# Transformer with gMLP, mixture of experts, attention variants and feed-forward layers

A Trainium2 kernel in Tile, and a series of changes to it. Each change is traced through the code, then its result is given.

The kernel keeps 256 rows of width 1024 in two resident tiles `x` and passes them through a gMLP layer, mixture-of-experts layers, several attention forms and feed-forward layers. Weights arrive by DMA from the SP queue into a ring of slots; for `proj_rows` and `acc_units`, `split` turns each tile into a high part on ScalarE and a remainder on VectorE, and TensorE adds three products per chunk in PSUM. In attention, `attend` interleaves projections with generators, one per pair of heads or, in `diff`, one per head, which `stages` advances between projections; `ready` holds back the value products until `v` exists. Each phase opens its SBUF and PSUM pools with fixed slot counts per tag. Recorded tile accesses supply the semaphores between engines, and `issue_after` adds ordering edges on one engine.

## The inputs

The reference program's inputs, by name, type and shape:

~~~text
x: float32 [1, 256, 1024]
c: float32 [1, 1024]
ada_w: float32 [2, 1024, 6144]
ada_b: float32 [2, 6144]
norm_mix: float32 [2, 1024]
norm_ffn: float32 [2, 1024]
a_w_in: float32 [1, 1024, 4096]
a_b_in: float32 [1, 4096]
a_ln_g: float32 [1, 2048]
a_ln_b: float32 [1, 2048]
a_w_s: float32 [1, 8, 128, 128]
a_b_s: float32 [1, 8, 128]
a_w_out: float32 [1, 2048, 1024]
kv_norm: float32 [1024]
kv_ada_w: float32 [1024, 2048]
kv_ada_b: float32 [2048]
kv_w_k: float32 [1024, 1024]
kv_w_v: float32 [1024, 1024]
b_w_q: float32 [1, 1024, 1024]
b_w_o: float32 [1, 1024, 1024]
moe_router: float32 [2, 1024, 64]
moe_bias: float32 [2, 64]
moe_w_gate: float32 [2, 64, 1024, 256]
moe_w_up: float32 [2, 64, 1024, 256]
moe_w_down: float32 [2, 64, 256, 1024]
sh_w_gate: float32 [2, 1024, 256]
sh_w_up: float32 [2, 1024, 256]
sh_w_down: float32 [2, 256, 1024]
final_norm: float32 [1024]
positions_2: int32 [1, 256]
norm_gains_2: float32 [4, 4, 1024]
a_w_in_2: float32 [2, 1024, 3072]
a_w_out_2: float32 [2, 1024, 1024]
a_lambda_2: float32 [2, 4, 64]
a_subln_2: float32 [2, 128]
b_w_in_2: float32 [1, 1024, 3072]
b_w_out_2: float32 [1, 1024, 1024]
c_w_in_2: float32 [1, 1024, 1280]
c_w_out_2: float32 [1, 1024, 1024]
c_sinks_2: float32 [1, 16]
ffn_w_gate_2: float32 [4, 1024, 2816]
ffn_w_up_2: float32 [4, 1024, 2816]
ffn_w_down_2: float32 [4, 2816, 1024]
~~~

## The kernel

This version passes the check below. Parts that the changes do not touch are left out, as marked.

~~~python
import math
from contextlib import ExitStack, nullcontext
import concourse.bass as bass
import concourse.tile as tile
from concourse import mybir
from numpy import float32 as np_f32
F32 = mybir.dt.float32
F32R = mybir.dt.float32r
BF16 = mybir.dt.bfloat16
I32 = mybir.dt.int32
AF = mybir.ActivationFunctionType
OP = mybir.AluOpType
AX = mybir.AxisListType
D = 1024
S = 256
NE = 64
RMS_EPS = 1e-6
LN_EPS = 1e-5
NEG = -1e30
RINGN = 3
ORDER = [('k', 0, 0), ('q', 0, 0), ('v', 0, 1), ('k', 1, 2), ('q', 1, 2), ('v', 1, 2)]
MORDER = [('k', 0, 0), ('q', 0, 0), ('v', 0, 1), ('k', 1, 2), ('q', 1, 2), ('v', 1, 2)]
WSTEPS = 2
R2 = 7
GMLP_TAGS = dict(z8=2, wT=1, uu=2, h4=4, ob=16, kx=4, gr=1, n2=5, j=1, a1=2, ar=1, hw=3, lw=3)
MOBA_TAGS = dict(qz=2, h4=8, ob=8, kx=3, v=2, gr=1, n2=4, ro=2, sm=2, pt=4, j=1, a1=4, ar=1, hw=3, lw=3)
TAGS2 = dict(qz=2, h4=4, ob=8, kx=3, v=2, gr=1, n2=4, ro=2, sm=2, pt=3, j=1, a1=4, hw=4, lw=4)
MOE_TAGS = dict(a8=1, xg=2, x8=2, kx=4, gr=1, n2=4, a1=6, r2=R2, vv=3, ar=1, j=1)
BANKS1 = dict(A=3, B=2, C=2, E=1)
BANKS2 = dict(A=4, B=2, C=2)
BANKSX = dict(G=2, X=2, C=1, Y=2, E=1)
DENSE = 2
CLASSES = [(128, 10), (64, 20), (32, 32)]
CAPS = [S] * DENSE + [c for c, n in CLASSES for _ in range(n)]
def place_order():
    out = [((r + 0.5) / DENSE, 0, ("full", r)) for r in range(DENSE)]
    r = DENSE
    for c, n in CLASSES:
        m = 128 // c
        out += [((j + 0.5) * m / n, m, ("part", r + m * j, c)) for j in range(n // m)]
        r += n
    return [x for _, _, x in sorted(out)]
class Net:
    def __init__(self, ctx, tc, ins, out, taps=None, upto=None):
        self.tc, self.nc, self.i, self.out = tc, tc.nc, ins, out
        self.upto = upto
        e = ctx.enter_context
        self.cst = e(tc.tile_pool(name="cst", bufs=1))
        self.ring = e(tc.tile_pool(name="ring", bufs=RINGN))
        self.sm = e(tc.tile_pool(name="sm", bufs=34))
        self.colp = e(tc.tile_pool(name="colp", bufs=14))
        self.stack = ExitStack()
        ctx.callback(self.stack.close)
    def phase(self, tags, banks, small=False):
        self.stack.close()
        self.ps = self.stack.enter_context(self.tc.tile_pool(name="ps", bufs=1, space=bass.MemoryType.PSUM,
                                                             reuse_waits="tile"))
        self.banks = banks
        self.pp = self.stack.enter_context(self.tc.tile_pool(name="pp", bufs=1, reuse_waits="tile"))
        self.rp = self.stack.enter_context(self.tc.tile_pool(name="rp", bufs=1, reuse_waits="tile")) if small else None
        self.tags = tags
        self.nload = 0
    def T(self, tag, shape, dt=F32):
        return self.pp.tile([128] + list(shape), dt, name=tag, tag=tag, bufs=self.tags[tag])
    def ts(self, n, p=128, dt=F32):
        return self.sm.tile([p, n], dt, name="sm", tag="sm", padded_shape=[128, 8])
    def col(self):
        return self.colp.tile([128, 8], F32, name="col", tag="col")
    def pw(self, tag, shape=(512,)):
        return self.ps.tile([128] + list(shape), F32, name=tag, tag=tag, bufs=self.banks[tag])
    def consts(self):
        nc, c = self.nc, self.cst
        it = self.T("a1", [128], I32)
        nc.gpsimd.iota(it, pattern=[[1, 128]], base=0, channel_multiplier=-1)
        self.ident = c.tile([128, 128], F32, name="ident")
        nc.vector.tensor_scalar(self.ident, it, 0.0, None, op0=OP.is_equal)
        self.gt = c.tile([128, 128], F32, name="gt")
        nc.vector.tensor_scalar(self.gt, it, 0.0, None, op0=OP.is_gt)
        self.le = c.tile([128, 128], F32, name="le")
        nc.vector.tensor_scalar(self.le, it, 0.0, None, op0=OP.is_le)
        self.ones = c.tile([128, 128], F32, name="ones")
        nc.vector.memset(self.ones, 1.0)
        self.sel = c.tile([128, 128], F32, name="sel")
# ... lines 84 to 86 left out
        self.io = c.tile([128, S], F32, name="io")
        nc.gpsimd.iota(self.io, pattern=[[1, S]], base=0, channel_multiplier=0,
                       allow_small_or_imprecise_dtypes=True)
        self.pio = c.tile([128, 2], F32, name="pio")
        nc.gpsimd.iota(self.pio, pattern=[[128, 2]], base=0, channel_multiplier=1,
                       allow_small_or_imprecise_dtypes=True)
        self.mhalf = c.tile([128, 2], F32, name="mhalf")
        nc.vector.memset(self.mhalf, -0.5)
    def load(self, srcs, shape):
        srcs = srcs if isinstance(srcs, list) else [srcs]
        r = self.tags.get("r2", 0)
        n = RINGN + r
        self.nload += 1
        if (self.nload * r) // n > (self.nload - 1) * r // n:
            t = self.T("r2", shape)
        else:
            t = self.ring.tile([128] + list(shape), F32, name="w", tag="w")
        for j, src in enumerate(srcs):
            self.nc.sync.dma_start(t if len(srcs) == 1 else t[:, j], src)
        return t
    def parts(self, f, h, l):
        self.nc.scalar.copy(h, f)
        self.nc.vector.tensor_sub(l, f, h.bitcast(F32))
    def split(self, w):
        h = self.T("hw", list(w.shape[1:]), F32R)
        l = self.T("lw", list(w.shape[1:]), F32R)
        n = w.shape[1] // min(2, w.shape[1])
        for a in range(0, w.shape[1], n):
            self.parts(w[:, a:a + n], h[:, a:a + n], l[:, a:a + n])
        return h, l
    def colload(self, src):
        t = self.col()
        self.nc.gpsimd.dma_start(t, src.rearrange("(p k) -> p k", k=8))
        return t
    def bc(self, src, n):
        return bass.AP(tensor=src.tensor, offset=src.offset, ap=[[0, 128], [1, n]])
    def row(self, tag, src, n):
        t = self.T(tag, [n])
        self.nc.gpsimd.dma_start(t, self.bc(src, n))
        return t
    def rstd(self, srcs, n, eps):
        nc = self.nc
        ss = self.ts(len(srcs))
        for j, s in enumerate(srcs):
            junk = self.T("j", [s.shape[1]], BF16)
            nc.scalar.activation(junk, s, AF.Square, scale=1.0 / math.sqrt(n), accum_out=ss[:, j:j + 1])
        r, a = self.ts(1), self.ts(1)
# ... lines 134 to 139 left out
    def norm_row(self, x):
        r = self.rstd([x], D, RMS_EPS)
        xn = self.T("kx", [D])
        self.nc.vector.tensor_scalar(xn, x, r, None, op0=OP.mult)
        return xn
    def rows_to(self, xn, mods, f):
        nc = self.nc
        for q in range(2):
            p = self.pw("C", (4, 128))
            for j in range(4):
                nc.tensor.transpose(p[:, j], xn[:, bass.ds(4 * q + j, 128, step=8)], self.ident)
            ks = slice(4 * q, 4 * q + 4)
            for n, (g, sh) in enumerate(mods):
                o = f(n, ks)
# ... lines 154 to 157 left out
    def to_T(self, xn, *mods):
        h = [(self.T("h4", [8, 128], F32R), self.T("h4", [8, 128], F32R)) for _ in mods]
        for n, ks, f in self.rows_to(xn, mods, lambda n, ks: self.T("n2", [4, 128])):
            self.parts(f, h[n][0][:, ks], h[n][1][:, ks])
        return h
    def to_full(self, xn, g, sh):
        hf = self.T("a8", [8, S])
        for t in range(2):
            for _ in self.rows_to(xn[t], [(g, sh)], lambda n, ks: hf[:, ks, 128 * t:128 * t + 128]):
                pass
        return hf
    def mm3(self, out, wa, xa, start, stop):
        nc = self.nc
        nc.tensor.matmul(out, wa[0], xa[0], start=start, stop=False)
        nc.tensor.matmul(out, wa[0], xa[1], start=False, stop=False)
        nc.tensor.matmul(out, wa[1], xa[0], start=False, stop=stop)
    def units_of(self, w, c0, n):
        wv = w.rearrange("(p k) n -> p k n", k=8)
        kn = 2048 // n
        return [self.load(wv[:, kn * j:kn * j + kn, c0:c0 + n], [kn, n]) for j in range(8 // kn)]
    def proj_rows(self, h, units, n, tag="A"):
        ws = [self.split(u) for u in units]
        kn = 8 // len(units)
        ps = [self.pw(tag), self.pw(tag)]
        for t in range(2):
            for k in range(8):
                hw, lw = ws[k // kn]
                if len(hw.shape) == 4:
                    wk = hw[:, :, k % kn, :], lw[:, :, k % kn, :]
                    o = ps[t][:, 0:n].rearrange("p (a b) -> p a b", a=2)
                else:
                    wk = hw[:, k % kn, :], lw[:, k % kn, :]
                    o = ps[t][:, 0:n]
                self.mm3(o, (h[t][0][:, k], h[t][1][:, k]), wk, k == 0, k == 7)
        return ps
    def out_unit(self, w, u):
        return self.load(w.rearrange("(m p) n -> p m n", p=128)[:, 2 * u:2 * u + 2], [2, D])
    def acc_units(self, accs, items, first, last, hold=None):
        nc = self.nc
        items = [(a, self.split(u)) for a, u in items]
        ins = None
        for t in range(2):
            tk = slice(t * 128, t * 128 + 128)
            for n, (a, w) in enumerate(items):
                with self.tc.issue_after(ins) if t and n == hold else nullcontext():
                    for m in range(2):
                        st = first and n == 0 and m == 0
                        sp = last and n == len(items) - 1 and m == 1
                        for (x, y, s0, s1) in ((0, 0, st, False), (0, 1, False, False), (1, 0, False, sp)):
                            for half in range(2):
                                ins = nc.tensor.matmul(accs[t][half], a[m][x][:, tk],
                                                       w[y][:, m, half * 512:half * 512 + 512], start=s0, stop=s1).ins
    def accs(self):
        return [[self.pw("A"), self.pw("A")], [self.pw("A"), self.pw("E" if "E" in self.banks else "A")]]
    def ada_init(self):
        nc = self.nc
        cc = self.col()
        nc.scalar.dma_start(cc, self.i["c"][0].rearrange("(p k) -> p k", k=8))
        sc = self.col()
        nc.scalar.activation(sc, cc, AF.Silu)
        self.crep = self.cst.tile([128, 8, 32], F32, name="crep")
        nc.vector.tensor_copy(self.crep, sc[:, :, None].to_broadcast([128, 8, 32]))
    def ada_steps(self, w, b, n, kind, res):
        nc = self.nc
        st = {}
        def unit(half, j):
# ... lines 224 to 243 left out
            if kind == "col":
                hp = slice(64 * half, 64 * half + 64)
                for k in range(8):
                    nc.tensor.matmul(q[hp, k:k + 1], row[:, bass.ds(k, 64, step=8)], self.sel[:, 0:1],
                                     start=True, stop=True)
                nc.vector.tensor_add(res["v"][hp], q[hp, 0:8], st["b"][hp])
            else:
                cs = slice(half * 512, half * 512 + 512)
                nc.vector.tensor_add(row[0:1], row[0:1], st["b"][0:1, cs])
                nc.tensor.matmul(q, self.sel, row, start=True, stop=True)
                nc.scalar.copy(res["v"][:, cs], q)
        return [lambda h=h, j=j: unit(h, j) for h in range(2) for j in range(2)]
    def gain(self, g, sc):
        r = self.col()
        self.nc.vector.scalar_tensor_tensor(r, sc, 1.0, g, op0=OP.add, op1=OP.mult)
        return r
    def mix_weights(self):
        nc, i = self.nc, self.i
        self.wT = self.T("wT", [8, 128])
        self.bs = self.cst.tile([128, 8], F32, name="bs")
# ... lines 264 to 278 left out
    def gmlp(self, h, fill):
# ... lines 280 to 282 left out
        st = self.sm.tile([128, 2, 4, 6], F32, name="bst", tag="bst", bufs=1)
# ... lines 284 to 340 left out
    def add_gated(self, accs, g, t):
        nc = self.nc
        for half in range(2):
            cs = slice(512 * half, 512 * half + 512)
            y = self.T("n2", [512])
            nc.vector.tensor_mul(y, accs[t][half], g[:, cs])
            nc.vector.tensor_add(self.x[t][:, cs], self.x[t][:, cs], y)
# ... lines 348 to 365 left out
    def route(self, hf, li):
# ... lines 367 to 371 left out
        eb = rp.tile([128, NE], F32, name="eb", tag="eb")
# ... lines 373 to 377 left out
        sc = rp.tile([128, 2, NE], F32, name="sc", tag="sc")
        nc.scalar.activation(sc, ps[:, 0:2], AF.Sigmoid)
        ch = rp.tile([128, 2, NE], F32, name="ch", tag="ch")
        nc.vector.tensor_add(ch, sc, eb[:, None, :].to_broadcast([128, 2, NE]))
        m8 = rp.tile([128, 16, 8], F32, name="m8", tag="m8")
# ... lines 383 to 385 left out
        gs = rp.tile([128, 2, 8], F32, name="gs", tag="gs")
        nc.vector.tensor_add(gs.rearrange("p t g -> p (t g)"), m8[:, :, 0], m8[:, :, 1])
        gk = rp.tile([128, 2, 8], F32, name="gk", tag="gk")
        for t in range(2):
            c1 = rp.tile([128, 8, 8], F32, name="c1", tag="c1")
            c2 = rp.tile([128, 8, 8], F32, name="c2", tag="c2")
# ... lines 392 to 398 left out
        pen = rp.tile([128, 2, 8], F32, name="pen", tag="pen")
# ... lines 400 to 403 left out
        msk = rp.tile([128, 2, NE], F32, name="msk", tag="msk")
        for t in range(2):
            t8 = rp.tile([128, 8], F32, name="t8", tag="t8")
# ... lines 407 to 414 left out
        kr = rp.tile([NE, NE], F32, name="kr", tag="kr")
        nc.vector.scalar_tensor_tensor(kr, pc[0:NE, 0], 64.0, self.io[0:NE, 0:NE], op0=OP.mult, op1=OP.subtract)
        cc = rp.tile([NE, 1], F32, name="cc", tag="cc")
        nc.vector.tensor_copy(cc, pc[0:NE, 1, 0:1])
        kc = rp.tile([NE, 1], F32, name="kc", tag="kc")
        nc.vector.tensor_scalar(kc, cc, 64.0, self.pio[0:NE, 0:1], op0=OP.mult, op1=OP.subtract)
        cmp = rp.tile([NE, NE], F32, name="cmp", tag="cmp")
        rk = rp.tile([NE, 1], F32, name="rk", tag="rk")
        nc.vector.tensor_scalar(cmp, kr, kc, 0.0, op0=OP.is_gt, op1=OP.add, accum_out=rk)
        pm = rp.tile([NE, NE], F32, name="pm", tag="pm")
# ... lines 425 to 427 left out
        ids = rp.tile([1, NE], I32, name="ids", tag="ids")
        nc.vector.tensor_copy(ids, pi[0:1, 0])
        rt["ids"] = ids
        wt = rp.tile([128, 2, NE], F32, name="wt", tag="wt")
# ... lines 432 to 437 left out
        mr = rp.tile([128, 2, NE], F32, name="mr", tag="mr")
        wk = rp.tile([128, 2, NE], F32, name="wk", tag="wk")
# ... lines 440 to 455 left out
        pos = rp.tile([128, 2, NE], F32, name="pos", tag="pos")
# ... lines 457 to 459 left out
        rr = rp.tile([128, 2, NE, 4], F32R, name="rr", tag="rr")
# ... lines 461 to 466 left out
        wo = rp.tile([128, 2, NE], F32, name="wo", tag="wo")
# ... lines 468 to 474 left out
        fl = rp.tile([NE, 2], F32, name="fl", tag="fl")
        nc.vector.tensor_tensor(fl[:, 0:1], po[0:NE, 0, 0:1], self.capc, op=OP.is_gt)
        idc = rp.tile([NE, 1], F32, name="idc", tag="idc")
# ... lines 478 to 481 left out
        q = rp.tile([NE, NE], F32, name="q", tag="q")
# ... lines 483 to 485 left out
        nov = rp.tile([1, 2], I32, name="nov", tag="nov")
# ... lines 487 to 490 left out
        oid = rp.tile([1, 2, NE], I32, name="oid", tag="oid")
# ... lines 492 to 494 left out
    def expert_w(self, li, e):
        i = self.i
        def one(w, kk):
            src = w[li, bass.ds(e, 1)]
            return src.rearrange("o (p k) n -> p (o k) n", k=8) if kk == 8 else \
                src.rearrange("o (m p) n -> p (o m) n", p=128)
        return (lambda: self.load(one(i["moe_w_gate"], 8), [8, 256]),
                lambda: self.load(one(i["moe_w_up"], 8), [8, 256]),
                lambda: self.load(one(i["moe_w_down"], 2), [2, 1024]))
    def rank_id(self, r):
        return self.nc.sync.value_load(self.rt["ids"][0:1, r:r + 1], min_val=0, max_val=NE - 1)
    def add_weighted(self, gate, wcol=None):
        nc = self.nc
        def out(t, cs, ps):
            v = self.T("vv", [512])
            if wcol:
                nc.vector.scalar_tensor_tensor(v, ps, wcol(t), gate["v"][:, cs], op0=OP.mult, op1=OP.mult)
            else:
                nc.vector.tensor_mul(v, ps, gate["v"][:, cs])
            nc.vector.tensor_add(self.x[t][:, cs], self.x[t][:, cs], v)
        return out
    def gather(self, groups, xh, xl, gm, sh):
        nc, rt = self.nc, self.rt
        n = len(groups) * 128
        P = self.T("n2", [2, S], F32R)
# ... lines 520 to 591 left out
    def moe_consts(self):
        nc, c = self.nc, self.cst
        self.low8 = c.tile([128, 8, 8], F32, name="low8")
# ... lines 595 to 597 left out
        self.caps = c.tile([128, NE], F32, name="caps")
# ... lines 599 to 607 left out
        self.capc = c.tile([NE, 1], F32, name="capc")
        nc.vector.tensor_copy(self.capc, p[0:NE, 0, 0:1])
    def moe(self, li, xn, g, sh, gate, gates, early=(), late=(), aside=lambda: None):
        nc, i = self.nc, self.i
        hf = self.to_full(xn, g, sh)
# ... lines 613 to 643 left out
    def overflow(self, li, hf, gate):
        nc, tc, rt = self.nc, self.tc, self.rt
        n = nc.values_load(rt["nov"][0:1, 0:1], min_val=0, max_val=NE)
        with tc.For_i(0, n, 1) as j:
            e = nc.sync.value_load(rt["oid"][0:1, 0, bass.ds(j, 1)], min_val=0, max_val=NE - 1)
            r = nc.vector.value_load(rt["oid"][0:1, 1, bass.ds(j, 1)], min_val=0, max_val=NE - 1)
            wc = self.ts(2)
            nc.vector.tensor_copy(wc, rt["wo"][:, :, bass.ds(r, 1)].rearrange("p t o -> p (t o)"))
            w = [f() for f in self.expert_w(li, e)]
            self.swiglu_full(hf, *w, self.add_weighted(gate, lambda t: wc[:, t:t + 1]))
    def attn_consts(self):
        nc, c = self.nc, self.cst
        self.ib = c.tile([128, 128], BF16, name="ib")
        nc.vector.tensor_copy(self.ib, self.ident)
        self.mc = c.tile([128, 128], BF16, name="mc")
# ... lines 659 to 661 left out
        self.mw = c.tile([128, 128], BF16, name="mw")
# ... lines 663 to 665 left out
        z = c.tile([128, 3, 128], F32, name="mstk")
# ... lines 667 to 671 left out
    def attn_tiles(self):
        self.qz = [self.T("qz", [2, 4, S]) for _ in range(2)]
        for a in range(2):
            for qz in self.qz:
                for b in range(2):
                    self.nc.gpsimd.memset(qz[64 * a:64 * a + 64, 1 - a, 2 * b:2 * b + 2], 0.0)
    def second_consts(self):
# ... lines 679 to 682 left out
        for inst, layer in ((0, 0), (1, 3)):
# ... lines 684 to 691 left out
            lam = c.tile([128, 1], F32, name=f"lam{inst}")
            nc.vector.tensor_sub(lam, s[:, 1:2], s[:, 0:1])
            nc.vector.tensor_scalar(lam, lam, -li, None, op0=OP.add)
            sg = c.tile([128, 1], F32, name=f"sg{inst}")
# ... lines 696 to 699 left out
        self.sk = c.tile([128, 16], F32, name="sinks")
        nc.gpsimd.dma_start(self.sk, self.bc(i["c_sinks_2"][0], 16))
    def rope_tables(self):
        nc, c = self.nc, self.cst
        pi = c.tile([128, 2], I32, name="posi")
        nc.gpsimd.dma_start(pi, self.i["positions_2"][0].rearrange("(t p) -> p t", p=128))
        pf = c.tile([128, 2], F32, name="posf")
# ... lines 707 to 716 left out
        for off, add in ((0.25, math.pi / 2), (0.0, 0.0)):
# ... lines 718 to 723 left out
            if add:
                nc.vector.tensor_scalar(r, r, add, None, op0=OP.add)
            nc.vector.tensor_scalar(r, r, 3.1415925, -3.1415925, op0=OP.min, op1=OP.max)
            f = self.T("a1", [2, 32])
            nc.scalar.activation(f, r, AF.Sin)
            out.append(f)
        cos, sin = out
        self.rope = c.tile([128, 2, 2, 2, 64], F32, name="rope")
        for s, f in enumerate((0.125, 1.0)):
            for h in range(2):
                cs = slice(32 * h, 32 * h + 32)
                nc.vector.tensor_scalar(self.rope[:, s, :, 0, cs], cos, f, None, op0=OP.mult)
                nc.vector.tensor_scalar(self.rope[:, s, :, 1, cs], sin, f if h else -f, None, op0=OP.mult)
    def do_rope(self, ps, n, s, t, out):
        nc = self.nc
        a = ps.rearrange("p (h d) -> p h d", d=64)
        b, e = self.T("n2", [n, 64]), self.T("n2", [n, 64])
        nc.vector.tensor_tensor(b, a, self.rope[:, s, t, 0, None, :].to_broadcast([128, n, 64]), op=OP.mult)
        for h in range(2):
            o, q = slice(32 * h, 32 * h + 32), slice(32 - 32 * h, 64 - 32 * h)
            nc.vector.tensor_tensor(e[:, :, o], a[:, :, q],
                                    self.rope[:, s, t, 1, None, o].to_broadcast([128, n, 32]), op=OP.mult)
        nc.vector.tensor_tensor(out.rearrange("p (h d) -> p h d", d=64), b, e, op=OP.add)
    def rows_T(self, rows, nb):
        ps = self.pw("C", (4, 128))
        for b in range(nb):
            self.nc.tensor.transpose(ps[:, b], rows[:, 128 * b:128 * b + 128], self.ident)
        return ps[:, 0:nb]
    def rows(self, ps, t, rope, s):
        r = self.T("ro", [512])
        if rope:
            self.do_rope(ps[t], 8, s, t, r)
        else:
            self.nc.scalar.activation(r, ps[t], AF.Copy, scale=1.0 if s else 0.125)
        return self.rows_T(r, 4)
    def k_T(self, ps, rope):
        k = self.T("kx", [4, S])
        for t in range(2):
            self.nc.scalar.copy(k[:, :, 128 * t:128 * t + 128], self.rows(ps, t, rope, 1))
        return k
    def q_T(self, ps, rope, g):
        nc = self.nc
        for t in range(2):
            p = self.rows(ps, t, rope, 0)
            for a in range(2):
                hs = slice(64 * a, 64 * a + 64)
                eng = nc.scalar.copy if a else nc.vector.tensor_copy
                eng(self.qz[g][hs, a, :, 128 * t:128 * t + 128], p[hs])
    def softmax(self, c, kT, win, sm, sink=None):
        nc = self.nc
        pss = []
        for a in range(2):
# ... lines 776 to 783 left out
            nc.tensor.matmul(ps[:, 2], self.ib, self.mc, start=False, stop=True, skip_group_check=True)
            pss.append(ps)
        mx = self.ts(6)
        m3 = mx.rearrange("p (a b) -> p a b", b=3)
        for a in range(2):
            nc.vector.tensor_reduce(m3[:, a], pss[a][:, 0:3], axis=AX.X, op=OP.max)
        nm = self.ts(4)
        n2 = nm.rearrange("p (a b) -> p a b", b=2)
        nc.vector.tensor_tensor(m3[:, :, 1], m3[:, :, 1], m3[:, :, 2], op=OP.max)
        if sink is not None:
            nc.vector.tensor_tensor(m3[:, :, 0:2], m3[:, :, 0:2], sink[:, :, None].to_broadcast([128, 2, 2]), op=OP.max)
        nc.vector.tensor_scalar(n2, m3[:, :, 0:2], -1.0, None, op0=OP.mult)
        su = self.ts(4)
        for a in range(2):
            nc.scalar.activation(sm[:, a, 0], pss[a][:, 0], AF.Exp, bias=nm[:, 2 * a:2 * a + 1],
                                 accum_out=su[:, 2 * a:2 * a + 1])
            nc.scalar.activation(sm[:, a, 1:3], pss[a][:, 1:3], AF.Exp, bias=nm[:, 2 * a + 1:2 * a + 2],
                                 accum_out=su[:, 2 * a + 1:2 * a + 2])
        if sink is not None:
            es = self.ts(4)
            nc.vector.tensor_tensor(es.rearrange("p (a b) -> p a b", b=2), n2,
                                    sink[:, :, None].to_broadcast([128, 2, 2]), op=OP.add)
            nc.scalar.activation(es, es, AF.Exp)
            nc.vector.tensor_add(su, su, es)
        return su
    def pT(self, p):
        nc = self.nc
        ps = self.pw("C", (4, 128))
        for b in range(3):
            nc.tensor.transpose(ps[:, b], p[:, b], self.ident)
        o = self.T("pt", [3, 128])
        nc.scalar.copy(o, ps[:, 0:3])
        return o
    def pv_pair(self, pts, vs):
        nc = self.nc
        o = self.pw("C")[:, 0:S]
        for a in range(2):
            nc.tensor.matmul(o[64 * a:64 * a + 64], vs(a, 0), pts[a][:, 0:2].rearrange("p b q -> p (b q)"),
                             start=True, stop=False)
        for a in range(2):
            nc.tensor.matmul(o[64 * a:64 * a + 64, 128:256], vs(a, 1), pts[a][:, 2], start=False, stop=True)
        return o
    def softmax_pair(self, c, kT, vs, win, out, sink=None):
        nc = self.nc
        sm = self.T("sm", [2, 3, 128])
        su = self.softmax(c, kT, win, sm, sink)
        rs = self.ts(4)
        nc.vector.reciprocal(rs, su)
        for a in range(2):
            nc.vector.tensor_scalar(sm[:, a, 0], sm[:, a, 0], rs[:, 2 * a:2 * a + 1], None, op0=OP.mult)
            nc.vector.tensor_scalar(sm[:, a, 1:3], sm[:, a, 1:3], rs[:, 2 * a + 1:2 * a + 2], None, op0=OP.mult)
        yield
        pts = [self.pT(sm[:, a]) for a in range(2)]
        yield c // 4
        self.parts(self.pv_pair(pts, vs), *out)
    def stick_pair(self, c, kT, vs, out):
        nc = self.nc
        st, pts = [], []
        for a in range(2):
            q = self.qz[c // 4][:, a, c % 4]
            ps = self.pw("B", (4, 128))
            fl = ps[:, 0:2].rearrange("p b q -> p (b q)")
            nc.tensor.matmul(fl, kT[:, 0:128], q, start=True, stop=False, skip_group_check=True)
            nc.tensor.matmul(ps[:, 2], kT[:, 128:256], q[:, 128:256], start=False, stop=False, skip_group_check=True)
            z = ps[:, 0:3]
            le = self.T("sm", [2, 3, 128])
            l, e = le[:, 0], le[:, 1]
            nc.vector.tensor_scalar(l, z, 0.0, None, op0=OP.max)
            nc.vector.scalar_tensor_tensor(e, l, -2.0, z, op0=OP.mult, op1=OP.add)
            with self.tc.issue_after(self.tables):
                nc.scalar.activation(e, e, AF.Exp)
            nc.scalar.activation(e, e, AF.Ln, bias=1.0)
            nc.vector.tensor_add(l, l, e)
            nc.vector.tensor_mul(l, l, self.mstk)
            st.append((ps, fl, z, l))
        yield
        for ps, fl, z, l in st:
            nc.tensor.matmul(fl, self.le, l[:, 0:2].rearrange("p b q -> p (b q)"), start=False, stop=False,
                             skip_group_check=True)
            nc.tensor.matmul(ps[:, 1], self.ones, l[:, 2], start=False, stop=False, skip_group_check=True)
            nc.tensor.matmul(ps[:, 2], self.le, l[:, 2], start=False, stop=True, skip_group_check=True)
            p = self.T("pt", [3, 128])
            nc.scalar.activation(p, z, AF.Exp)
            for b in (0, 2):
                nc.gpsimd.affine_select(p[:, b], p[:, b], pattern=[[1, 128]], compare_op=OP.is_gt, fill=0.0,
                                        base=0, channel_multiplier=-1)
            pts.append(p)
        yield c // 4
        self.parts(self.pv_pair(pts, vs), *out)
    def diff_head(self, c, kT, v, lam, sg, out):
        nc = self.nc
# ... lines 875 to 897 left out
        yield
        q = self.rows_T(on.rearrange("p t e -> p (t e)"), 2).rearrange("p t e -> p (t e)")
        nc.scalar.activation(out[0], q, AF.Copy, scale=sg)
        nc.vector.scalar_tensor_tensor(out[1], q, sg, out[0].bitcast(F32), op0=OP.mult, op1=OP.subtract)
    def stages(self, n, ready=2):
        for _ in range(n):
            if self.coming:
                self.under.append([self.coming.pop(0)(), None])
            for e in list(self.under):
                if e[1] is not None and e[1] >= ready:
                    continue
                with self.tc.high_priority(offset=500):
                    e[1] = next(e[0], self)
                if e[1] is self:
                    self.under.remove(e)
    def attend(self, wq, q0, hq, wk, k0, hk, wv, v0, hv, wo, rope, core, order=ORDER, fill=lambda: None):
        nc = self.nc
        o = [(self.T("ob", [2, S], F32R), self.T("ob", [2, S], F32R)) for _ in range(4)]
        self.under, self.coming = [], []
        ready = 0
        kT = [None, None]
        v = [self.T("v", [2, 512]) for _ in range(2)]
        for what, g, steps in order:
            c0 = 512 * g
            if what == "k":
                ps = self.proj_rows(hk, self.units_of(wk, k0 + c0, 512), 512)
                self.stages(steps, ready)
                kT[g] = self.k_T(ps, rope)
            elif what == "q":
                ps = self.proj_rows(hq, self.units_of(wq, q0 + c0, 512), 512)
                self.stages(steps, ready)
                self.q_T(ps, rope, g)
                self.coming += [lambda c=c, g=g, n=4 * g + c: core(
                    n, kT[g][:, c], v[g][:, :, 128 * c:128 * c + 128], self.of_chunk(o, n)) for c in range(4)]
            else:
                ps = self.proj_rows(hv, self.units_of(wv, v0 + c0, 512), 512)
                self.stages(steps, ready)
                for t in range(2):
                    nc.scalar.copy(v[g][:, t], ps[t])
                ready = g + 1
            fill()
        while self.under or self.coming:
            self.stages(1)
        return self.attn_out(o, wo)
    @staticmethod
    def of_chunk(o, n):
        return o[n // 2][0][:, n % 2], o[n // 2][1][:, n % 2]
    def attn_out(self, o, wo):
        accs = self.accs()
        it = [(tuple(self.of_chunk(o, 2 * u + m) for m in range(2)), self.out_unit(wo, u)) for u in range(4)]
        self.acc_units(accs, it, True, True, max(4 - self.tags["hw"], 0))
        return accs
    @staticmethod
    def of_pair(v):
        return lambda a, t: v[:, t, 64 * a:64 * a + 64]
    def moba(self, hk, hq, fill):
        i = self.i
        return self.attend(i["b_w_q"][0], 0, hq, i["kv_w_k"], 0, hk, i["kv_w_v"], 0, hk, i["b_w_o"][0], False,
                           lambda c, k, v, o: self.softmax_pair(c, k, self.of_pair(v), False, o), MORDER, fill)
    def stick(self, h):
        w = self.i["b_w_in_2"][0]
        with self.tc.issue_after(self.silu):
            self.tables = self.nc.scalar.preload_act_table_set("natural_log_exp_and_others").ins
        return self.attend(w, 0, h, w, 1024, h, w, 2048, h, self.i["b_w_out_2"][0], False,
                           lambda c, k, v, o: self.stick_pair(c, k, self.of_pair(v), o))
    def diff(self, h, inst):
        i = self.i
        w = i["a_w_in_2"][inst]
        return self.attend(w, 0, h, w, 1024, h, w, 2048, h, i["a_w_out_2"][inst], True,
                           lambda c, k, v, o: self.diff_head(c, k, v, self.lam[inst], self.sg[inst], o))
    def window(self, h):
        nc, i = self.nc, self.i
        w = i["c_w_in_2"][0]
        o = [(self.T("ob", [2, S], F32R), self.T("ob", [2, S], F32R)) for _ in range(4)]
        ps = self.proj_rows(h, self.units_of(w, 1024, 256), 256)
        v, kT = self.T("v", [2, 128]), self.T("kx", [2, S])
        for t in range(2):
            nc.scalar.copy(v[:, t], ps[t][:, 128:256])
# ... lines 976 to 980 left out
        for g in range(2):
            self.q_T(self.proj_rows(h, self.units_of(w, 512 * g, 512), 512), True, g)
            self.coming += [lambda g=g, n=4 * g + c: self.softmax_pair(
                n, kT[:, g], lambda a, t: v[:, t, 64 * g:64 * g + 64], True, self.of_chunk(o, n),
                self.sk[:, 2 * n:2 * n + 2])
                for c in range(4)]
            self.stages(WSTEPS if g == 0 else 4)
        while self.under or self.coming:
            self.stages(1)
        return self.attn_out(o, i["c_w_out_2"][0])
    def ffn(self, h, li):
        nc, i = self.nc, self.i
        nu = i["ffn_w_gate_2"].shape[2] // 256
        wg = i["ffn_w_gate_2"][li].rearrange("(p k) n -> p k n", k=8)
        wu = i["ffn_w_up_2"][li].rearrange("(p k) n -> p k n", k=8)
        accs, pend = None, []
        for u in range(nu):
            cs = slice(256 * u, 256 * u + 256)
            un = [self.load([wg[:, 4 * j:4 * j + 4, cs], wu[:, 4 * j:4 * j + 4, cs]], [2, 4, 256]) for j in range(2)]
            ps = self.proj_rows(h, un, 512, "B" if u else "A")
            acts = []
            for t in range(2):
                s = self.T("a1", [256])
                self.silu = nc.scalar.activation(s, ps[t][:, 0:256], AF.Silu).ins
                nc.vector.tensor_mul(s, s, ps[t][:, 256:512])
                acts.append(s)
            if u == 1:
                accs = self.accs()
            if pend and u < nu - 2:
                self.acc_units(accs, [pend.pop(0)], u == 1, False)
            ah, al = self.T("ob", [2, S], F32R), self.T("ob", [2, S], F32R)
            pt = self.pw("C", (2, 2, 128))
            for t in range(2):
                for m in range(2):
                    nc.tensor.transpose(pt[:, t, m], acts[t][:, 128 * m:128 * m + 128], self.ident)
                tk = slice(128 * t, 128 * t + 128)
                self.parts(pt[:, t], ah[:, :, tk], al[:, :, tk])
            pend.append((tuple((ah[:, m], al[:, m]) for m in range(2)), self.out_unit(i["ffn_w_down_2"][li], u)))
        self.acc_units(accs, pend, False, True, 0)
        return accs
    def add_normed(self, accs, g, t):
        nc = self.nc
        r = self.rstd(accs[t], D, RMS_EPS)
        for half in range(2):
            cs = slice(512 * half, 512 * half + 512)
            y = self.T("n2", [512])
            nc.vector.scalar_tensor_tensor(y, accs[t][half], r, g[:, cs], op0=OP.mult, op1=OP.mult)
            nc.vector.tensor_add(self.x[t][:, cs], self.x[t][:, cs], y)
    def second(self, h):
        ng = self.i["norm_gains_2"]
        for li in range(4):
            kind, inst = li % 3, li // 3
# ... lines 1033 to 1041 left out
            for t in range(2):
                with self.tc.high_priority(offset=500):
                    self.add_normed(accs, gr, t)
                    h += self.to_T(self.norm_row(self.x[t]), (g, None))
# ... lines 1046 to 1052 left out
            for t in range(2):
                with self.tc.high_priority(offset=500):
                    self.add_normed(accs, gr, t)
                    if li < 3:
# ... lines 1057 to 1059 left out
    def store(self):
        for t in range(2):
            self.nc.sync.dma_start(self.out[0, 128 * t:128 * t + 128], self.x[t])
    def start(self):
        self.x = [self.cst.tile([128, D], F32, name=f"x{t}") for t in range(2)]
        for t in range(2):
            self.nc.sync.dma_start(self.x[t], self.i["x"][0, 128 * t:128 * t + 128])
    def run(self):
# ... lines 1068 to 1073 left out
        R = [[{} for _ in range(6)] for _ in range(2)]
        K = [{}, {}]
        def steps(li, *ns):
            return [f for n in ns for f in self.ada_steps(i["ada_w"][li], i["ada_b"][li], n, kinds[n], R[li][n])]
        xn = [self.norm_row(x) for x in self.x]
        gm = self.colload(i["norm_mix"][0])
        for f in steps(0, 1, 0):
            f()
        self.mix_weights()
        todo = []
        def fill():
            for f in todo[0:2]:
                f()
            del todo[0:2]
        def rest():
            while todo:
                fill()
        todo += steps(0, 2, 4, 3)
        h = [self.to_T(x, (self.gain(gm, R[0][1]["v"]), R[0][0]["v"]))[0] for x in xn]
        accs = self.gmlp(h, fill)
        rest()
        xn = []
# ... lines 1096 to 1103 left out
        kv = [f for n in (1, 0) for f in self.ada_steps(i["kv_ada_w"], i["kv_ada_b"], n, "col", K[n])]
        self.moe(0, xn, g, R[0][3]["v"], R[0][5], steps(0, 5), steps(1, 1, 0) + kv, (), self.second_consts)
        if self.upto == "moe0":
            return self.store()
        self.phase(MOBA_TAGS, BANKS1)
        self.attn_tiles()
        todo += steps(1, 2, 4, 3)
        gk = self.gain(self.colload(i["kv_norm"]), K[1]["v"])
        gq = self.gain(self.colload(i["norm_mix"][1]), R[1][1]["v"])
        h = [self.to_T(self.norm_row(x), (gk, K[0]["v"]), (gq, R[1][0]["v"])) for x in self.x]
        accs = self.moba([a[0] for a in h], [a[1] for a in h], fill)
        rest()
        for t in range(2):
# ... lines 1117 to 1121 left out
        g = self.gain(self.colload(i["norm_ffn"][1]), R[1][4]["v"])
        self.moe(1, xn, g, R[1][3]["v"], R[1][5], steps(1, 5))
        self.phase(TAGS2, BANKS2)
        self.attn_tiles()
# ... lines 1126 to 1146 left out
        self.store()
def build(tc, ins, out, taps=None, upto=None):
    with ExitStack() as ctx:
        n = Net(ctx, tc, ins, out, taps, upto)
        ctx.enter_context(tc.manual_schedule(engines={mybir.EngineType.SP}))
        n.run()
_INS = ["x", "c", "ada_w", "ada_b", "norm_mix", "norm_ffn", "a_w_in", "a_b_in", "a_ln_g", "a_ln_b", "a_w_s", "a_b_s",
# ... lines 1154 to 1157 left out
def kernel(**inputs):
# ... lines 1159 to 1163 left out
    for name in _INS:
        a = np.ascontiguousarray(inputs[name])
        arrays[f"in_{name}_dram"] = a
        ins[name] = nc.dram_tensor(f"in_{name}_dram", a.shape, mybir.dt.from_np(a.dtype), kind="ExternalInput").ap()
    out = nc.dram_tensor("out_0_dram", (1, S, D), F32, kind="ExternalOutput").ap()
# ... lines 1169 to 1173 left out
~~~

## The check

Each version is built for the chip and then run in the instruction-level simulator with its race detector on. The run must end, and the outputs must be finite and agree with the reference within bounds. A version can fail by a data race (a PSUM bank conflict among them), a semaphore race, a deadlock, NaN or inf, wrong values, a read of memory that it has not written, or a refusal by the build. The simulator fills memory that was never written with NaN and refuses most reads of bytes that still belong to an earlier tile. Tile gives a tile its slot at its first write; tiles of one tag take their slots in the order in which the code first writes them, while other ready work may be reordered; a deadlock over slots is found when the kernel is built.

## Change 1, to the kernel above

~~~diff
--- before.py
+++ after.py
@@ -110,7 +110,7 @@
     def split(self, w):
         h = self.T("hw", list(w.shape[1:]), F32R)
         l = self.T("lw", list(w.shape[1:]), F32R)
-        n = w.shape[1] // min(2, w.shape[1])
+        n = w.shape[1] // min(4, w.shape[1])
         for a in range(0, w.shape[1], n):
             self.parts(w[:, a:a + n], h[:, a:a + n], l[:, a:a + n])
         return h, l
~~~

The change makes `split` convert a weight tile into `hw` and `lw` in up to four slices along its second dimension, where it used up to two. Two things are to be checked: whether the slices cover all of `hw` and `lw` exactly once for every shape that `load` returns, and whether each subtraction in `parts` reads its slice of `h` only after `scalar.copy` has written it.

`units_of` loads `[kn, n]` with `kn = 2048 // n`, so the printed widths 512 and 256 give a second dimension of 4 and 8. `out_unit` loads `[2, D]` and `ffn` loads `[2, 4, 256]`, both with 2. The step `w.shape[1] // min(4, w.shape[1])` is then 1, 2 and 1. `range(0, w.shape[1], n)` starts slices at 0, 1, 2, 3, at 0, 2, 4, 6, or at 0, 1. Each step divides its dimension, so the slices meet without gap or overlap and the matmuls read only written bytes.

In `parts`, `nc.scalar.copy(h, f)` writes one slice of `hw`, and `nc.vector.tensor_sub(l, f, h.bitcast(F32))` reads that same range on another engine. The bitcast changes the dtype only. The write and the read are recorded on one tile, so the subtraction carries a wait on the copy's completion. Other slices touch disjoint ranges. Both `self.T` calls stay outside the loop, so four passes still occupy one `hw` and one `lw` slot.

Verdict: it passes the check.

Result: the version passed the check.

## Change 2, to the kernel above

~~~diff
--- before.py
+++ after.py
@@ -945,7 +945,7 @@
     def attn_out(self, o, wo):
         accs = self.accs()
         it = [(tuple(self.of_chunk(o, 2 * u + m) for m in range(2)), self.out_unit(wo, u)) for u in range(4)]
-        self.acc_units(accs, it, True, True, max(4 - self.tags["hw"], 0))
+        self.acc_units(accs, it, True, True, 0)
         return accs
     @staticmethod
     def of_pair(v):
~~~

The change makes `attn_out` always pass 0 as `hold` to `acc_units`, in place of a value computed from the number of `hw` slots. Two things are to be checked: whether each of the four `split` calls can get its `hw` and `lw` slots under the order that `issue_after(ins)` imposes in every phase, and whether each tile of `accs` still receives its start matmul first and its stop matmul last.

`acc_units` first calls `split` on all four items, and then reads each pair of tiles in both passes of `t`. An `hw` tile has eight reading matmuls per pass, so item 0 frees its slot only after its matmuls at `t` = 1. With `hold` 0, the block at `t` = 1, `n` = 0 is queued behind `ins`, which there is the last matmul of item 3 at `t` = 0. `TAGS2` has `hw=4` and holds all four items. `MOBA_TAGS` has `hw=3` and `lw=3`.

In `moba`, items 0, 1 and 2 take the three `hw` slots. Item 3's `nc.scalar.copy(h, f)` waits for one of them. The first to come free would be item 0's, after its second pass; that pass waits behind item 3's matmul, which needs item 3's `hw`. Items 1 and 2 come later still in the same accumulation, so the circle is closed.

The flags are intact: each of the four `accs` banks gets 24 matmuls, start on the first and stop on the last. The slots alone deadlock the build.

Verdict: it deadlocks.

Result: the version deadlocked.

~~~text
DeadlockException: Deadlock detected!
Tile hw_7785 (needed by I-7787, InstTensorCopy from kernel.py::108) is waiting for a slot of tag 'hw' (without tag= or offset=, a tile's tag is its name) of pool 'pp' (bufs=3); all of that tag's slots are held by hw_7767, hw_7773, hw_7779.
If the tiles on a line above must be live at the same time, raise bufs= for their tag or give some of them another tag.
  line 1169, in kernel: with tile.TileContext(nc) as tc:
~~~

## Change 3, to the kernel above

~~~diff
--- before.py
+++ after.py
@@ -19,7 +19,7 @@
 NEG = -1e30
 RINGN = 3
 ORDER = [('k', 0, 0), ('q', 0, 0), ('v', 0, 1), ('k', 1, 2), ('q', 1, 2), ('v', 1, 2)]
-MORDER = [('k', 0, 0), ('q', 0, 0), ('v', 0, 1), ('k', 1, 2), ('q', 1, 2), ('v', 1, 2)]
+MORDER = [('k', 0, 0), ('q', 0, 0), ('k', 1, 1), ('q', 1, 2), ('v', 0, 2), ('v', 1, 2)]
 WSTEPS = 2
 R2 = 7
 GMLP_TAGS = dict(z8=2, wT=1, uu=2, h4=4, ob=16, kx=4, gr=1, n2=5, j=1, a1=2, ar=1, hw=3, lw=3)
~~~

The change reorders `MORDER` so that both k and both q projections precede the two v projections, with adjusted step counts. Two things are to be checked: whether every `pv_pair` is traced only after its `v[g]` has been written, and whether the `pt` slots and `C` banks taken by `pT` can always be released while pairs wait for `ready` to advance.

A pair of heads yields `c // 4` before `pv_pair`, and `stages` skips it while that value is at least `ready`. `ready = g + 1` is set after the `nc.scalar.copy(v[g][:, t], ps[t])` calls, so no `pv_pair` is traced before its `v[g]` is written. That place holds.

`MOBA_TAGS` gives `pt=4` and `BANKS1` gives `C=2`. With `ready` at 0, `('k', 1, 1)` starts pair 0, `('q', 1, 2)` traces `pT` for pairs 0 and 1, and `('v', 0, 2)` traces it for pairs 2 and 3. Pairs 0 and 1 fill the four `pt` slots, which only their `pv_pair` calls release, and those are traced under `('v', 1, 2)`.

Pair 2's two `pT` calls take both `C` banks, and each `nc.scalar.copy(o, ps[:, 0:3])` waits for a fifth or sixth `pt` slot, holding its bank. Pair 3's two `C` tiles come next, and the `self.pw("C")` of pair 0's `pv_pair` stands behind them in first-write order. So `pt` waits for `pv_pair`, `pv_pair` for `C`, and `C` for `pt`: a deadlock.

Verdict: it deadlocks.

Result: the version deadlocked.

~~~text
DeadlockException: Deadlock detected!
Tile pt_7368 (needed by I-7369, InstTensorCopy from kernel.py::815) is waiting for a slot of tag 'pt' (without tag= or offset=, a tile's tag is its name) of pool 'pp' (bufs=4); all of that tag's slots are held by pt_7179, pt_7185, pt_7219, pt_7225.
Tile C_7404 (needed by I-7405, InstMatmult from kernel.py::813) is waiting for a slot of tag 'C' (without tag= or offset=, a tile's tag is its name) of pool 'ps' (bufs=2); all of that tag's slots are held by C_7364, C_7370.
Tile B_7621 (needed by I-7622, InstMatmult from kernel.py::778) is waiting for a slot of tag 'B' (without tag= or offset=, a tile's tag is its name) of pool 'ps' (bufs=2); all of that tag's slots are held by B_7581, B_7586.
[cut]
~~~

## Change 4, to the kernel above

~~~diff
--- before.py
+++ after.py
@@ -850,8 +850,7 @@
             l, e = le[:, 0], le[:, 1]
             nc.vector.tensor_scalar(l, z, 0.0, None, op0=OP.max)
             nc.vector.scalar_tensor_tensor(e, l, -2.0, z, op0=OP.mult, op1=OP.add)
-            with self.tc.issue_after(self.tables):
-                nc.scalar.activation(e, e, AF.Exp)
+            nc.scalar.activation(e, e, AF.Exp)
             nc.scalar.activation(e, e, AF.Ln, bias=1.0)
             nc.vector.tensor_add(l, l, e)
             nc.vector.tensor_mul(l, l, self.mstk)
~~~

The change removes the `issue_after(self.tables)` block around the first Exp in `stick_pair`, leaving that activation without an explicit edge to the table preload. Two things are to be checked: whether Exp and Ln each run with an activation table set that contains them wherever the scheduler places them, and whether the in-place accesses to `e` stay ordered by the tile dependencies alone.

`stick` still preloads `natural_log_exp_and_others`, which by the Trainium skill's page "ScalarE: Activation LUTs" contains both exp and ln. The dropped block put one ordering edge on the first Exp of each head; it supplied no data. The same page states that a compiler pass puts a table load before every activation that needs one. If the scheduler moves the Exp ahead of the preload, that pass supplies a set with Exp there and a set with Ln at the Ln. A different place can cost a table switch, but both functions find their entries.

`l` and `e` are views of one `sm` tile. VectorE writes `l`, then writes `e` from `l` and `z`; ScalarE rewrites `e` by Exp and again by Ln; `nc.vector.tensor_add(l, l, e)` reads it. Each step reads bytes that the previous one wrote, and the recorded accesses give each such pair its wait, on one engine or across two. The Exp takes no slot of its own, since `l` has already claimed the tile, so removing an edge leaves no new wait on a slot.

Verdict: it passes the check.

Result: the version passed the check.

## Change 5, on top of change 4

~~~diff
--- before.py
+++ after.py
@@ -19,7 +19,6 @@
 NEG = -1e30
 RINGN = 3
 ORDER = [('k', 0, 0), ('q', 0, 0), ('v', 0, 1), ('k', 1, 2), ('q', 1, 2), ('v', 1, 2)]
-MORDER = [('k', 0, 0), ('q', 0, 0), ('v', 0, 1), ('k', 1, 2), ('q', 1, 2), ('v', 1, 2)]
 WSTEPS = 2
 R2 = 7
 GMLP_TAGS = dict(z8=2, wT=1, uu=2, h4=4, ob=16, kx=4, gr=1, n2=5, j=1, a1=2, ar=1, hw=3, lw=3)
@@ -909,14 +908,14 @@
                     e[1] = next(e[0], self)
                 if e[1] is self:
                     self.under.remove(e)
-    def attend(self, wq, q0, hq, wk, k0, hk, wv, v0, hv, wo, rope, core, order=ORDER, fill=lambda: None):
+    def attend(self, wq, q0, hq, wk, k0, hk, wv, v0, hv, wo, rope, core, fill=lambda: None):
         nc = self.nc
         o = [(self.T("ob", [2, S], F32R), self.T("ob", [2, S], F32R)) for _ in range(4)]
         self.under, self.coming = [], []
         ready = 0
         kT = [None, None]
         v = [self.T("v", [2, 512]) for _ in range(2)]
-        for what, g, steps in order:
+        for what, g, steps in ORDER:
             c0 = 512 * g
             if what == "k":
                 ps = self.proj_rows(hk, self.units_of(wk, k0 + c0, 512), 512)
@@ -952,11 +951,9 @@
     def moba(self, hk, hq, fill):
         i = self.i
         return self.attend(i["b_w_q"][0], 0, hq, i["kv_w_k"], 0, hk, i["kv_w_v"], 0, hk, i["b_w_o"][0], False,
-                           lambda c, k, v, o: self.softmax_pair(c, k, self.of_pair(v), False, o), MORDER, fill)
+                           lambda c, k, v, o: self.softmax_pair(c, k, self.of_pair(v), False, o), fill)
     def stick(self, h):
         w = self.i["b_w_in_2"][0]
-        with self.tc.issue_after(self.silu):
-            self.tables = self.nc.scalar.preload_act_table_set("natural_log_exp_and_others").ins
         return self.attend(w, 0, h, w, 1024, h, w, 2048, h, self.i["b_w_out_2"][0], False,
                            lambda c, k, v, o: self.stick_pair(c, k, self.of_pair(v), o))
     def diff(self, h, inst):
@@ -997,23 +994,20 @@
             cs = slice(256 * u, 256 * u + 256)
             un = [self.load([wg[:, 4 * j:4 * j + 4, cs], wu[:, 4 * j:4 * j + 4, cs]], [2, 4, 256]) for j in range(2)]
             ps = self.proj_rows(h, un, 512, "B" if u else "A")
-            acts = []
+            ah, al = self.T("ob", [2, S], F32R), self.T("ob", [2, S], F32R)
+            pt = self.pw("C", (2, 2, 128))
             for t in range(2):
                 s = self.T("a1", [256])
-                self.silu = nc.scalar.activation(s, ps[t][:, 0:256], AF.Silu).ins
+                nc.scalar.activation(s, ps[t][:, 0:256], AF.Silu)
                 nc.vector.tensor_mul(s, s, ps[t][:, 256:512])
-                acts.append(s)
+                for m in range(2):
+                    nc.tensor.transpose(pt[:, t, m], s[:, 128 * m:128 * m + 128], self.ident)
+                tk = slice(128 * t, 128 * t + 128)
+                self.parts(pt[:, t], ah[:, :, tk], al[:, :, tk])
             if u == 1:
                 accs = self.accs()
             if pend and u < nu - 2:
                 self.acc_units(accs, [pend.pop(0)], u == 1, False)
-            ah, al = self.T("ob", [2, S], F32R), self.T("ob", [2, S], F32R)
-            pt = self.pw("C", (2, 2, 128))
-            for t in range(2):
-                for m in range(2):
-                    nc.tensor.transpose(pt[:, t, m], acts[t][:, 128 * m:128 * m + 128], self.ident)
-                tk = slice(128 * t, 128 * t + 128)
-                self.parts(pt[:, t], ah[:, :, tk], al[:, :, tk])
             pend.append((tuple((ah[:, m], al[:, m]) for m in range(2)), self.out_unit(i["ffn_w_down_2"][li], u)))
         self.acc_units(accs, pend, False, True, 0)
         return accs
~~~

The change drops `MORDER`, the `order` parameter and the table preload, and moves the transposes and `parts` in `ffn` ahead of `accs` and `acc_units`. Two things are to be checked: whether the new order of first writes to `ob`, `C`, `A` and `a1` lets every slot be released in time, and whether all callers of `attend` bind their arguments correctly with no remaining use of `self.tables` or `self.silu`.

In `ffn` each unit takes two `ob`, one `C` and two `a1` tiles, against `ob=8`, `C=2` and `a1=4`. Each `s` is free after its two transposes, and `pt` after both `parts` calls; neither now waits for that unit's `acc_units`. Unit u writes its pair while the pair of unit u-1 is pending, four `ob` tiles; the last call has three pairs pending, six. Unit 0's projection holds two `A` banks, read only by its Silu and multiply, both traced before unit 1 writes the four `accs` banks. `proj_rows` still precedes `acc_units`, so `hw` keeps its order. Every `ob`, `C`, `A`, `a1` and `hw` slot that a first write in `ffn` has to wait for has a release already traced.

`attend` now takes `fill` as its thirteenth argument after `self`, and `moba` passes thirteen with `fill` last; `stick` and `diff` stop at `core`. `ORDER` holds the same six tuples as `MORDER` did. The diff removes the assignment of `self.silu` together with its use in `stick`; `stick_pair` in the version it starts from issues Exp without `self.tables`. By the Trainium skill's page "ScalarE: Activation LUTs", a compiler pass places the loads that Exp and Ln need.

Verdict: it passes the check.

Result: the version passed the check.
